# A change to a kernel

A Trainium2 kernel in Tile. Each change is traced through the code before it is run; then its result is given, and at the end why.

## The inputs

From the reference program:

~~~python
D_MODEL = 1024
BATCH = 1
SEQ = 1024
DEPTH = 1
N_META = 16
SSM_WIDTH = 1024
SSM_GROUP = 16
SSM_GROUPS = SSM_WIDTH // SSM_GROUP
SSM_STATE = 64
DT_MIN = 1e-3
DT_MAX = 1e-1
HGRN_WIDTH = 1024
HGRN_HEAD_DIM = 128
HGRN_HEADS = HGRN_WIDTH // HGRN_HEAD_DIM
HGRN_CHUNK = 16
D_FF = 2816
CONV_WIDTH = 3
EPS = 1e-6
IN_COLS = SSM_WIDTH + 4 * HGRN_WIDTH + 2 * D_MODEL
kernel_name = 'hybrid_s5_hgrn2_gated_merge_block'
_drawn_inputs = setup_inputs
def setup_inputs(seed: int = 0) -> dict:
    key = jax.random.key(seed)
    ks = jax.random.split(key, 24)
    f32 = jnp.float32
    def nrm(k, shape, scale):
        return jax.random.normal(k, shape, f32) * scale
    n_idx = jnp.arange(SSM_STATE, dtype=f32)
    return {
        'x': nrm(ks[0], (BATCH, SEQ, D_MODEL), 1.0),
        'meta_tokens': nrm(ks[1], (N_META, D_MODEL), 1.0),
        'mix_norm_g': 1.0 + nrm(ks[2], (DEPTH, D_MODEL), 0.02),
        'w_in': nrm(ks[3], (DEPTH, D_MODEL, IN_COLS), D_MODEL ** -0.5),
        'ssm_lambda_re': -0.5 + nrm(ks[4], (DEPTH, SSM_GROUPS, SSM_STATE), 0.01),
        'ssm_lambda_im': math.pi * n_idx + nrm(ks[5], (DEPTH, SSM_GROUPS, SSM_STATE), 0.01),
        'ssm_log_dt': jax.random.uniform(ks[6], (DEPTH, SSM_GROUPS), f32, math.log(DT_MIN), math.log(DT_MAX)),
        'ssm_b_re': nrm(ks[7], (DEPTH, SSM_GROUPS, SSM_STATE, SSM_GROUP), (2 * SSM_GROUP) ** -0.5),
        'ssm_b_im': nrm(ks[8], (DEPTH, SSM_GROUPS, SSM_STATE, SSM_GROUP), (2 * SSM_GROUP) ** -0.5),
        'ssm_c_re': nrm(ks[9], (DEPTH, SSM_GROUPS, SSM_GROUP, SSM_STATE), SSM_STATE ** -0.5),
        'ssm_c_im': nrm(ks[10], (DEPTH, SSM_GROUPS, SSM_GROUP, SSM_STATE), SSM_STATE ** -0.5),
        'ssm_d': nrm(ks[11], (DEPTH, SSM_WIDTH), 1.0),
        'ssm_w_glu': nrm(ks[12], (DEPTH, SSM_WIDTH, SSM_WIDTH), SSM_WIDTH ** -0.5),
        'w_ssm_proj': nrm(ks[13], (DEPTH, SSM_WIDTH, D_MODEL), SSM_WIDTH ** -0.5),
        'hgrn_lb_logits': nrm(ks[14], (DEPTH + 1, HGRN_WIDTH), 0.1),
        'hgrn_norm_g': 1.0 + nrm(ks[15], (DEPTH, HGRN_HEAD_DIM), 0.02),
        'w_hgrn_proj': nrm(ks[16], (DEPTH, HGRN_WIDTH, D_MODEL), HGRN_WIDTH ** -0.5),
        'w_out': nrm(ks[17], (DEPTH, D_MODEL, D_MODEL), D_MODEL ** -0.5),
        'ffn_norm_g': 1.0 + nrm(ks[18], (DEPTH, D_MODEL), 0.02),
        'w_up': nrm(ks[19], (DEPTH, D_MODEL, 2 * D_FF), D_MODEL ** -0.5),
        'conv_w': nrm(ks[20], (DEPTH, CONV_WIDTH, 2 * D_FF), CONV_WIDTH ** -0.5),
        'conv_b': nrm(ks[21], (DEPTH, 2 * D_FF), 0.01),
        'w_down': nrm(ks[22], (DEPTH, D_FF, D_MODEL), D_FF ** -0.5),
        'final_norm_g': 1.0 + nrm(ks[23], (D_MODEL,), 0.02),
    }
def setup_inputs(seed=0):
    import zlib
    import numpy as np
    out = dict(_drawn_inputs(seed))
    spreads = {}
    factors = {'mix_norm_g': 3.572,
     'ssm_lambda_re': 64.0,
     'ssm_lambda_im': 25.256,
     'ssm_log_dt': 25.84,
     'ssm_b_re': 36.152,
     'ssm_b_im': 35.768,
     'ssm_c_re': 35.968,
     'ssm_c_im': 35.872,
     'hgrn_norm_g': 8.0,
     'ffn_norm_g': 12.265,
     'conv_b': 23.195,
     'final_norm_g': 8.447}
    for name, (base, spread) in spreads.items():
        noise = np.random.default_rng([zlib.crc32(name.encode()), seed]).standard_normal(out[name].shape)
        drawn = base * np.exp(spread * noise) if base else spread * noise
        out[name] = __import__('jax').numpy.asarray(drawn.astype(out[name].dtype))
    for name, factor in factors.items():
        out[name] = (out[name] * factor).astype(out[name].dtype)
    return out
~~~

## The kernel

This version passes the check below. Parts that the changes do not touch are left out, as marked.

~~~python
import math
from contextlib import ExitStack
import concourse.bass as bass
import concourse.tile as tile
from concourse import mybir
from concourse.masks import make_identity
from concourse._compat import with_exitstack
F32 = mybir.dt.float32
F32R = mybir.dt.float32r
I32 = mybir.dt.int32
U8 = mybir.dt.uint8
BF16 = mybir.dt.bfloat16
AF = mybir.ActivationFunctionType
ALU = mybir.AluOpType
MUL, ADD, SUB, MAX, MIN = ALU.mult, ALU.add, ALU.subtract, ALU.max, ALU.min
DRAM = bass.MemoryType.DRAM
PSUM = bass.MemoryType.PSUM
P = 128
D = 1024
NK = D // P
NM = 16
NT = D + NM
T0 = 14
N1 = NT - T0
FF = 2816
NF = FF // P
EPS = 1e-6
TC = 8
NC = NT // TC
NTL = [(0, 344), (344, 344), (688, 352)]
N1L = [(0, 342), (342, 342), (684, 342)]
HB = 528
NPO = (0, 2, 4, 5)
NJ0 = 2
NHH = 12
KN = 640
NGATE = (3, 1, 1, 1, 1, 1, 1, 1, 6)
NWARM = 9
MAGIC = 12582912.0
# ... lines 40 to 49 left out
):
    nc = tc.nc
    WQ = nc.sync
    V, S, G, PE, SY = nc.vector, nc.scalar, nc.gpsimd, nc.tensor, nc.sync
    def tt(e, o, a, b, op):
        e.tensor_tensor(out=o, in0=a, in1=b, op=op)
    def ts(e, o, a, s1, op0, s2=None, op1=None):
        if op1 is None:
            e.tensor_scalar(out=o, in0=a, scalar1=s1, scalar2=None, op0=op0)
        else:
            e.tensor_scalar(out=o, in0=a, scalar1=s1, scalar2=s2, op0=op0, op1=op1)
    def stt(e, o, a, s, b, op0, op1):
        e.scalar_tensor_tensor(out=o, in0=a, scalar=s, in1=b, op0=op0, op1=op1)
    def act(o, i, f, **kw):
        S.activation(out=o, in_=i, func=f, **kw)
    def scan(o, a, b, init, op0, op1):
        V.tensor_tensor_scan(out=o, data0=a, data1=b, initial=init, op0=op0, op1=op1)
    def bc(ap, ax, shape):
        return ap.unsqueeze(ax).to_broadcast(shape)
    const = ctx.enter_context(tc.tile_pool(name="const", bufs=1))
    wpool = ctx.enter_context(tc.tile_pool(name="wpool", bufs=2))
    psums = [tc.alloc_tile_pool(name="psum1", bufs=1, space=PSUM)]
    dram = ctx.enter_context(tc.tile_pool(name="dram", bufs=1, space=DRAM))
    def cst(shape, name, dt=F32):
        return const.tile(shape, dt, name=name)
    def pj():
        return psums[-1].tile([P, 512], F32, tag="pj", name="pj", bufs=7 if len(psums) == 1 else 3)
    def sm():
        return psums[-1].tile([P, 512], F32, tag="sm", name="sm", bufs=1 if len(psums) == 1 else 5)
    phase1 = ExitStack()
    phase1.enter_context(tc.manual_schedule())
    ident = cst([P, P], "ident")
    make_identity(nc, ident)
    ones1 = cst([P, 1], "ones1")
    G.memset(ones1, 1.0)
    g1s, g2s = cst([P, NK], "g1s"), cst([P, NK], "g2s")
    SY.dma_start(g1s, g1)
    def rsqrt(y, v, t, h):
        ts(V, y.bitcast(I32), v.bitcast(I32), 1, ALU.logical_shift_right)
        ts(V, y.bitcast(I32), y.bitcast(I32), -1.0, MUL, float(0x5F3759DF), ADD)
        ts(V, h, v, -0.5, MUL)
        for _ in range(3):
            tt(V, t, y, y, MUL)
            tt(V, t, t, h, MUL)
            stt(V, y, t, 1.5, y, ADD, MUL)
    def token_rstd(acc, n, dst, pool):
        nt = (n + P - 1) // P
        last = n - (nt - 1) * P
        ps = sm()
        for i in range(nt):
            m = min(P, n - P * i)
            for j, a in enumerate(acc):
                PE.matmul(
                    ps[:m, i : i + 1], a[:, P * i : P * i + m], ones1, start=(j == 0), stop=(j == len(acc) - 1)
                )
        v, y, t, h = (pool.tile([P, 9], F32, name=f"tr{j}_{n}", tag=f"tr{j}") for j in range(4))
# ... lines 106 to 110 left out
        for b in range(0, n, 512):
            w = min(512, n - b)
            ps = sm()
            for i in range(b // P, (b + w + P - 1) // P):
                m = min(P, n - P * i)
                o = P * i - b
                PE.matmul(
                    ps[:, o : o + m], y[:m, i : i + 1].to_broadcast([m, P]), ident[:m, :m], start=True, stop=True
                )
            S.copy(out=dst[:, b : b + w], in_=ps[:, :w])
            yield
    def step(g, n=1):
        for _ in range(n):
            next(g, None)
    def load_raw(src):
        raw = wpool.tile([P, NK, P], F32, tag="wr", name="wr")
        WQ.dma_start(raw, src)
        return raw
    def load_w(src):
        return split_w(load_raw(src))
    def split_w(raw):
        hi = wpool.tile([P, NK, P], F32R, tag="wh", name="wh")
        lo = wpool.tile([P, NK, P], F32R, tag="wl", name="wl")
        S.copy(out=hi, in_=raw)
        tt(V, lo, raw, hi.bitcast(F32), SUB)
        return hi, lo
    def proj_tile(hl, ah, al, off, s, l):
        hi, lo = hl
        ps = pj()
        n = 0
        for k in range(NK):
            for w, x in ((hi, ah), (hi, al), (lo, ah)):
                PE.matmul(
                    ps[:, :l], w[:, k, :], x[:, k, off + s : off + s + l], start=(n == 0), stop=(n == 3 * NK - 1)
                )
                n += 1
        return ps[:, :l]
    def proj_steps(src, ah, al, off, tiles, evac):
        hl = load_w(src)
        for s, l in tiles:
            evac(proj_tile(hl, ah, al, off, s, l), s, l)
            yield
    def proj(*a):
        for _ in proj_steps(*a):
            pass
    slot_a = tc.alloc_tile_pool(name="slot_a", bufs=1, side="right")
    ah = slot_a.tile([P, NK, NT], F32R, name="ah")
    al = slot_a.tile([P, NK, NT], F32R, name="al")
    u_d = [dram.tile([P, TC, NC], F32, name=f"u_d{b}") for b in range(NK)]
    y_d = [dram.tile([P, TC, NC - 1], F32, name=f"y_d{b}") for b in range(NK)]
    yb_d = [dram.tile([P, N1], F32, name=f"yb_d{b}") for b in range(NK)]
    ga_d = [dram.tile([P, N1], F32, name=f"ga_d{b}") for b in range(2 * NK)]
    t_d = [dram.tile([P, 32, NC], F32, name=f"t_d{i}") for i in range(3)]
    ap_d = dram.tile([TC, 2, 64, 64], F32, name="ap_d")
    s5c = tc.alloc_tile_pool(name="s5c", bufs=1)
    XK = s5c.tile([P, 64, 9], F32, name="XK")
    YK = s5c.tile([P, 64, 9], F32, name="YK")
    X2 = s5c.tile([P, 64], F32, name="X2")
    Y2 = s5c.tile([P, 64], F32, name="Y2")
    r8 = s5c.tile([P, 64], F32, name="r8")
    mV = s5c.tile([P, HB], BF16, name="mV")
    mC = s5c.tile([P, HB], BF16, name="mC")
    mE = s5c.tile([P, HB], BF16, name="mE")
    cmask = s5c.tile([P, P], U8, name="cmask")
    lbs = s5c.tile([P, 2, NK], F32, name="lbs")
    c0 = s5c.tile([P, NK], F32, name="c0")
    c1 = s5c.tile([P, NK], F32, name="c1")
    hgh = s5c.tile([P, 1], F32, name="hgh")
    dds = s5c.tile([16, 64], F32, name="dds")
    p1 = tc.alloc_tile_pool(name="p1", bufs=1, side="right")
    p0 = tc.alloc_tile_pool(name="p0", bufs=1)
    accs = [p0.tile([P, NT], F32, name=f"acc{i}") for i in range(2)]
    rstd = p0.tile([P, NT], F32, name="rstd")
    def masks():
        for m, starts in ((mV, [(0, 32)]), (mC, []), (mE, [(31, 32)])):
            G.memset(m, 0.0)
            for a, st in starts:
                G.memset(m[:, 0:512].rearrange("p (a b) -> p a b", b=st)[:, :, a : a + 1], 1.0)
        G.memset(mV[:, 512:513], 1.0)
        G.memset(mV[:, 16:528].rearrange("p (a b) -> p a b", b=128)[:, :, 0:1], 1.0)
        G.memset(mC[:, 0:1], 1.0)
        G.memset(mC[:, 16:528].rearrange("p (a b) -> p a b", b=128)[:, :, 0:1], 1.0)
        G.memset(mE[:, 16:528].rearrange("p (a b) -> p a b", b=128)[:, :, 127:128], 1.0)
        G.memset(mE[:, 15:16], 1.0)
        cmf = p1.tile([P, P], F32, name="cmf")
        G.memset(cmf, 1.0)
        for r in range(4):
            R = slice(32 * r, 32 * r + 32)
            G.affine_select(
                out=cmf[R, 0:32], in_=cmf[R, 0:32], pattern=[[1, 32]], compare_op=ALU.is_ge, fill=0.0, base=0,
                channel_multiplier=-1,
            )
        V.tensor_copy(out=cmask, in_=cmf)
    def small_consts():
        SY.dma_start(lbs, lbl)
        SY.dma_start(hgh, hgn)
        SY.dma_start(dds, dd)
        yield
        ts(V, hgh, hgh, 0.5, MUL)
        df = p1.tile([P, NK], F32, name="lbdf")
        tt(V, df, lbs[:, 0, :], lbs[:, 1, :], SUB)
        act(df, df, AF.Tanh, scale=0.5)
        ts(V, df, df, 0.5, MUL, 0.5, ADD)
        ts(V, c0, df, 0.5, MUL, 0.5, ADD)
        ts(V, c1, df, -0.5, MUL, 0.5, ADD)
    def cmul(e, orr, oi, ar, ai, br, bi, t1, t2):
        tt(e, t1, ar, br, MUL)
        tt(e, t2, ai, bi, MUL)
        tt(e, orr, t1, t2, SUB)
        tt(e, t1, ar, bi, MUL)
        tt(e, t2, ai, br, MUL)
        tt(e, oi, t1, t2, ADD)
    def s5_params():
        W = 160
        def pt(name):
            return p1.tile([P, W], F32, name=name)
        EP = p1.tile([P, 8, 2, 32], F32, name="EP")
        lr, li, dt = pt("lr"), pt("li"), pt("dt")
        SY.dma_start(lr, lre)
        SY.dma_start(li, lim)
        SY.dma_start(dt, ldt)
        yield
        n, r, q = pt("pn"), pt("pr"), pt("pq")
        def exp_(o, x):
            ts(V, x, x, -87.0, MAX, 88.0, MIN)
            ts(V, n, x, LOG2E, MUL, MAGIC, ADD)
            ts(V, n, n, -MAGIC, ADD)
            stt(V, r, n, -LN2H, x, MUL, ADD)
            stt(V, r, n, -LN2L, r, MUL, ADD)
            cs = [1.0 / math.factorial(i) for i in range(8)]
            ts(V, q, r, cs[7], MUL)
            for i in range(6, 0, -1):
                stt(V, q, q, cs[i], r, ADD, MUL)
            ts(V, q, q, 1.0, ADD)
            ts(V, r.bitcast(I32), n, 127.0, ADD, 8388608.0, MUL)
            tt(V, o, q, r, MUL)
        exp_(dt, dt)
        yield
        mag, th = pt("mag"), pt("th")
        tt(V, mag, lr, dt, MUL)
        exp_(mag, mag)
        yield
        tt(V, th, li, dt, MUL)
        ts(V, n, th, 1.0 / (2 * math.pi), MUL, MAGIC, ADD)
        ts(V, n, n, -MAGIC, ADD)
        for c in (PI2A, PI2B, PI2C):
            stt(V, th, n, -c, th, MUL, ADD)
        ts(V, th, th, 0.5, MUL)
        h2, sn, cs = pt("h2"), pt("sn"), pt("cs")
        tt(V, h2, th, th, MUL)
        sc = [(-1.0) ** i / math.factorial(2 * i + 1) for i in range(7)]
        cc = [(-1.0) ** i / math.factorial(2 * i) for i in range(8)]
        ts(V, sn, h2, sc[6], MUL)
        for i in range(5, 0, -1):
            stt(V, sn, sn, sc[i], h2, ADD, MUL)
        stt(V, sn, sn, 1.0, th, ADD, MUL)
        yield
        ts(V, cs, h2, cc[7], MUL)
# ... lines 269 to 275 left out
        yield
        L2, L1, L3 = slice(0, 64), slice(64, 128), slice(128, 160)
        e = [(cs[:, L3], sn[:, L3])]
        w1, w2 = h2[:, 0:32], h2[:, 32:64]
        for i in range(10):
            c, s = e[-1]
            if i < 2:
                nx = p1.tile([P, 2, 32], F32, name=f"ex{i}")
# ... lines 284 to 302 left out
        pw = p1.tile([P, 2, 9, W], F32, name="pw")
        t1 = p1.tile([P, 4, W], F32, name="pt1")
        t2 = p1.tile([P, 4, W], F32, name="pt2")
# ... lines 306 to 310 left out
        for m in (1, 2, 4):
            br = bc(pw[:, 0, m, :], 1, [P, m, W])
            bi = bc(pw[:, 1, m, :], 1, [P, m, W])
            cmul(
                V, pw[:, 0, m + 1 : 2 * m + 1, :], pw[:, 1, m + 1 : 2 * m + 1, :], pw[:, 0, 1 : m + 1, :],
# ... lines 316 to 322 left out
        V.reciprocal(out=den, in_=den)
# ... lines 324 to 334 left out
        LO, HI = slice(0, 64), slice(64, 128)
        pg = [pw[:, ri, :, L2].rearrange("p k g -> p g k") for ri in range(2)]
        V.tensor_copy(out=XK[LO], in_=pg[0][LO])
# ... lines 338 to 340 left out
        V.tensor_copy(out=X2[LO], in_=cre[LO, L2])
        V.tensor_copy(out=X2[HI], in_=cim[HI, L2])
        ts(V, Y2[LO], cim[LO, L2], -1.0, MUL)
        V.tensor_copy(out=Y2[HI], in_=cre[HI, L2])
# ... lines 345 to 348 left out
        apw = p1.tile([64, 2, TC, 64], F32, name="apw")
        t3, t4 = (t[LO].rearrange("p a b -> p (a b)")[:, 0 : TC * 64].rearrange("p (a b) -> p a b", a=TC) for t in (t1, t2))
        cmul(
            V, apw[:, 0], apw[:, 1], pw[LO, 0, 0:TC, L1], pw[LO, 1, 0:TC, L1], bc(cre[LO, L1], 1, [64, TC, 64]),
            bc(cim[LO, L1], 1, [64, TC, 64]), t3, t4,
        )
        for j in range(TC):
            SY.dma_start(ap_d[j].rearrange("r g p -> g r p"), apw[:, :, TC - 1 - j, :])
    def s5_tables(EP, a, e):
        tC = tb.tile([P, 16, NC], F32, name=f"tC{a}")
        tS = tb.tile([P, 16, NC], F32, name=f"tS{a}")
        t1 = tb.tile([P, 16, 32], F32, name=f"t1{a}")
        t2 = tb.tile([P, 16, 32], F32, name=f"t2{a}")
        cols = slice(16 * a, 16 * a + 16)
        e.memset(tC[:, :, 0:1], 1.0)
        e.memset(tS[:, :, 0:1], 0.0)
# ... lines 365 to 385 left out
    def by_j(t):
        return t.rearrange("p (c j) -> p c j", j=TC)
    uts = [p1.tile([P, TC, NC], F32, tag="ut", name="ut", bufs=3) for _ in range(2)]
    def part(ut, s, l):
        return ut.rearrange("p j c -> p c j")[:, s // TC : (s + l) // TC, :]
    warm = accs[1][:, 0:256].bitcast(BF16)
    V.memset(accs[1][:, 0:256], 0.0)
    wps = sm()
    for i in range(NWARM):
        PE.matmul(wps, warm[:, 0:P], warm, start=True, stop=True)
    def w3(pool, n):
        return [pool.tile([P, NK, P], d, tag=t, name=t, bufs=n) for t, d in (("wr", F32), ("wh", F32R), ("wl", F32R))]
    def banks():
        return [pj() for _ in NTL]
    w01 = [w3(p0, 1), w3(wpool, 2)]
    pss = [banks(), banks()]
    xrs = [p0.tile([P, NT], F32, name=f"xr{k}") for k in range(NK)]
    def chunk(w3_, pst, k):
        raw, hi, lo = w3_
        for n, (w, x) in enumerate(((hi, ah), (lo, ah), (hi, al))):
            for ps, (s, l) in zip(pst, NTL):
                PE.matmul(
                    ps[:, :l], w[:, k, :], x[:, k, s : s + l], start=(k == 0 and n == 0), stop=(k == NK - 1 and n == 2)
                )
    def b01(i, k):
        chunk(w01[i], pss[i], k)
    def evac_u(ut, pst):
        for ps, (s, l) in zip(pst, NTL):
            S.copy(out=part(ut, s, l), in_=by_j(ps[:, :l]))
    def split_into(w3_):
        raw, hi, lo = w3_
        S.copy(out=hi, in_=raw)
        tt(V, lo, raw, hi.bitcast(F32), SUB)
    def square(k):
        on_pool = k in (0, 2, 4)
        a = accs[0 if on_pool else 1]
        d = a if k < 2 else p0.tile([P, NT], F32, tag="sq", name="sq", bufs=2)
        if on_pool:
            tt(G, d, xrs[k], xrs[k], MUL)
        else:
            act(d, xrs[k], AF.Square)
        if k > 1:
            tt(G if on_pool else V, a, a, d, ADD)
    def x_cols(k):
        return NTL if k < 2 else [(0, NT)]
    consts = small_consts()
    masks()
    for k in range(NK):
        for i, (raw, hi, lo) in enumerate(w01):
            if k % 2 == i:
                c = slice(k - i, k - i + 2)
                WQ.dma_start(raw[:, c, :], wi[i][:, c, :])
        xr = xrs[k]
# ... lines 439 to 444 left out
    for k in range(NK):
        for i, (raw, hi, lo) in enumerate(w01):
            if k % 2 == i:
                c = slice(k - i, k - i + 2)
                S.copy(out=hi[:, c, :], in_=raw[:, c, :])
                tt(V, lo[:, c, :], raw[:, c, :], hi[:, c, :].bitcast(F32), SUB)
        for s, l in x_cols(k):
            e = slice(s, s + l)
            act(ah[:, k, e], xrs[k][:, e], AF.Copy, scale=g1s[:, k : k + 1])
            stt(V, al[:, k, e], xrs[k][:, e], g1s[:, k : k + 1], ah[:, k, e].bitcast(F32), MUL, SUB)
# ... lines 455 to 471 left out
    def scale_out(i):
        u0 = uts[i].rearrange("p j c -> p c j")
        tt(V, u0, u0, by_j(rstd), MUL)
        SY.dma_start(u_d[i], uts[i])
    def renorm(k):
        S.copy(out=ah[:, k, :], in_=xrs[k])
        tt(V, al[:, k, :], xrs[k], ah[:, k, :].bitcast(F32), SUB)
    ps23 = [banks(), banks()]
# ... lines 480 to 492 left out
    for i in (2, 3):
        uts.append(p1.tile([P, TC, NC], F32, tag="ut", name="ut", bufs=3))
# ... lines 495 to 500 left out
    def u_tile(b, ut, s, l):
        S.copy(out=part(ut, s, l), in_=by_j(proj_tile(hl, ah, al, 0, s, l)))
    hpa = tc.alloc_tile_pool(name="hpa", bufs=1, reuse_waits="tile")
    tb = tc.alloc_tile_pool(name="tb", bufs=1, side="right")
    step(consts)
    for b in range(4, NK):
        if b > 4:
            hl = load_w(wi[b])
        ut = p1.tile([P, TC, NC], F32, tag="ut", name="ut", bufs=3)
# ... lines 510 to 516 left out
    def full(h, name):
        return hps[h % 2].tile([P, NT + 1], F32, tag="hf", name=name, bufs=4)
    def half(name):
        return hps[1].tile([P, HB], F32, tag="hh", name=name, bufs=NHH)
    def ev_copy(dst):
        def f(ps, s, l):
            S.copy(out=dst[:, s : s + l], in_=ps)
        return f
    def ev_tanh(dst):
        def f(ps, s, l):
            act(dst[:, s : s + l], ps, AF.Tanh, scale=0.5)
        return f
    def hgrn_proj_in(h, st):
        vT, f, q, gt = (full(h, n) for n in ("vT", "f", "q", "gt"))
        st.extend((q, f, vT, gt))
        def ev_silu(ps, s, l):
            th = hpa.tile([P, 342], F32, tag="hs", name="th", bufs=3)
            act(th, ps, AF.Tanh, scale=0.5)
            S.copy(out=gt[:, s : s + l], in_=ps)
            stt(V, gt[:, s : s + l], th, 1.0, gt[:, s : s + l], ADD, MUL)
        yield from proj_steps(wi[24 + h], ah, al, 0, NTL, ev_copy(vT))
        yield from proj_steps(wi[16 + h], ah, al, 0, NTL, ev_tanh(f))
        G.memset(f[:, NT : NT + 1], 0.0)
        act(f[:, 0:NT], f[:, 0:NT], AF.Identity, scale=c1[:, h : h + 1], bias=c0[:, h : h + 1])
        yield from proj_steps(wi[8 + h], ah, al, T0, N1L, ev_copy(q))
        yield from proj_steps(wi[32 + h], ah, al, T0, N1L, ev_silu)
    def chunks(ap):
        return ap.rearrange("p (n b) -> p n b", n=4)
    def o_norm(po, n, m, gt, cols, carry_o0=None):
        ss = hps[1].tile([P, 4], F32, tag="n0", name="ss", bufs=2)
# ... lines 547 to 549 left out
        y, t, hh = (hps[1].tile([P, 4], F32, tag=f"n{j}", name=f"n{j}", bufs=2) for j in (1, 2, 3))
        ts(V, ss[:m, :n], ss[:m, :n], 1.0 / P, MUL, EPS, ADD)
        rsqrt(y[:m, :n], ss[:m, :n], t[:m, :n], hh[:m, :n])
        on = half("on")
        tt(
            V, on[:m, : n * P].rearrange("p (n b) -> p n b", n=n), po[:m, : n * P].rearrange("p (n b) -> p n b", n=n),
            bc(y[:m, :n], 2, [m, n, P]), MUL,
        )
        def fin():
            pb = sm()
            for i in range(n):
                PE.transpose(pb[:, i * m : (i + 1) * m], on[:m, i * P : (i + 1) * P], ident[:m, :m])
            g = gt[:, cols : cols + n * m]
            stt(V, g, pb[:, : n * m], hgh, g, MUL, MUL)
        return fin
    def hgrn_mix(h, hh, carry, q, f, vT, gt):
        if True:
            x0 = 512 * hh
            fx = f[:, x0 : x0 + HB]
            k, Vp, Wp, Cp = half("k"), half("V"), half("W"), half("C")
# ... lines 570 to 573 left out
            vtok = half("vtok")
            pv = sm()
            for n in range(4):
                PE.transpose(pv[:, n * P : (n + 1) * P], vT[:, x0 + 16 + n * P : x0 + 16 + (n + 1) * P], ident)
            S.copy(out=vtok[:, 0:512], in_=pv)
            yield
            q4 = q[:, x0 + 2 : x0 + 514].rearrange("p (a b) -> p a b", b=32)
            V4 = Vp[:, 16:528].rearrange("p (a b) -> p a b", b=32)
            W4 = Wp[:, 16:528].rearrange("p (a b) -> p a b", b=32)
            Rt, Qb, ko = half("R"), half("Qb"), half("ko")
            R4 = Rt[:, 0:512].rearrange("p (a b) -> p a b", b=32)
            Q4 = Qb[:, 0:512].rearrange("p (a b) -> p a b", b=32)
            V.reciprocal(out=R4[:, :, 0:16], in_=W4[:, :, 0:16])
            V.reciprocal(out=R4[:, :, 16:32], in_=V4[:, :, 16:32])
            K6 = Kb[:, 0 : 4 * KN].rearrange("p (n i w) -> p n i w", n=4, w=160)
            def by32(ap):
                return ap.rearrange("p (n i w) -> p n i w", n=4, w=32)
            tt(V, K6[:, :, :, 0:32], by32(k[:, 0:512]), by32(Wp[:, 0:512]), MUL)
            K4 = Kb[:, 16 : 16 + 4 * KN].rearrange("p (n e) -> p n e", n=4)
            V3 = chunks(Vp[:, 16:528])
            for i in (1, 2, 3):
                w = 32 * i - 16
                tt(
                    V, K4[:, :, 128 * i : 128 * i + w], K4[:, :, 128 * (i - 1) : 128 * (i - 1) + w],
                    V3[:, :, 32 * i + 15 : 32 * i + 16].to_broadcast([P, 4, w]), MUL,
                )
            ko3 = chunks(ko[:, 0:512])
            tt(
                V, ko3[:, :, 0:112], K4[:, :, 384 : 384 + 112], V3[:, :, 127:128].to_broadcast([P, 4, 112]), MUL,
            )
            tt(V, ko3[:, :, 112:128], chunks(k[:, 16:528])[:, :, 112:128], chunks(Wp[:, 16:528])[:, :, 112:128], MUL)
            yield
            tt(V, K6[:, :, :, 32:48], by32(k[:, 16:528])[:, :, :, 16:32], by32(Rt[:, 0:512])[:, :, :, 16:32], MUL)
            tt(V, Q4[:, :, 0:16], q4[:, :, 0:16], R4[:, :, 0:16], MUL)
            tt(V, Q4[:, :, 16:32], q4[:, :, 16:32], V4[:, :, 16:32], MUL)
            pk = sm()
            nn = 4 if hh == 0 else 3
            for n in range(nn):
                PE.transpose(pk[:, n * P : (n + 1) * P], ko[:, n * P : (n + 1) * P], ident)
            kot = half("kot")
            S.copy(out=kot[:, : nn * P], in_=pk[:, : nn * P])
            if hh == 0:
                m0 = hps[1].tile([P, 4], F32, tag="m0", name="m0", bufs=1)
                V.reciprocal(out=m0[:, 0:2], in_=Wp[:, 14:16])
                tt(V, m0[:, 2:4], m0[:, 0:2], q[:, 0:2], MUL)
                p0 = sm()
                PE.transpose(p0[:16, 0:P], vT[:, 0:16], ident)
                PE.transpose(p0[:16, P : 2 * P], Kb[:, 0:16], ident)
                PE.matmul(p0[:16, 2 * P : 2 * P + 2], Kb[:, 0:16], m0[:, 2:4], start=True, stop=True)
                vk0 = hps[1].tile([16, 2 * P], F32, tag="vk0", name="vk0", bufs=1)
                S.copy(out=vk0, in_=p0[:16, 0 : 2 * P])
                s0 = hps[1].tile([16, 2], F32, tag="s0", name="s0", bufs=1)
                tt(V, s0, p0[:16, 2 * P : 2 * P + 2], m16, MUL)
                po0 = sm()
                PE.matmul(po0[:, P : 2 * P], vk0[:, P : 2 * P], vk0[:, 0:P], start=True, stop=True)
                PE.matmul(po0[:2, 0:P], s0, vk0[:, 0:P], start=True, stop=True)
            yield
            pp = sm()
            for n in range(nn):
                PE.matmul(
                    pp[:, n * P : (n + 1) * P], kot[:, n * P : (n + 1) * P], vtok[:, n * P : (n + 1) * P], start=True,
                    stop=True,
                )
            St = half("St")
            if hh == 0:
                S.copy(out=St[:, 0:P], in_=po0[:, P : 2 * P])
                o_norm(po0, 1, 2, gt, 0)()
            else:
                V.tensor_copy(out=St[:, 0:P], in_=carry)
            for n in range(nn):
                dst = carry if n == 3 else St[:, (n + 1) * P : (n + 2) * P]
                x = 16 + n * P + 127
                stt(V, dst, St[:, n * P : (n + 1) * P], Cp[:, x : x + 1], pp[:, n * P : (n + 1) * P], MUL, ADD)
            tt(V, Cp[:, 16:528], Cp[:, 16:528], q[:, x0 + 2 : x0 + 514], MUL)
            psc = sm()
            for n in range(4):
                for i in range(4):
                    e = 16 + KN * n + 128 * i
                    m = 32 * (i + 1)
                    PE.matmul(
                        psc[:m, n * P + 32 * i : n * P + 32 * i + 32], Kb[:, e : e + m],
                        Qb[:, n * P + 32 * i : n * P + 32 * i + 32], start=True, stop=True,
                    )
            sT = sTs[hh]
            for r in range(4):
                R = slice(32 * r, 32 * r + 32)
                w = P - 32 * r
                V.copy_predicated(
                    out=sT[R, :, 32 * r : P], mask=bc(cmask[R, 0:w], 1, [32, 4, w]),
                    data=psc[R, :].rearrange("p (n b) -> p n b", n=4)[:, :, 32 * r : P],
                )
            yield
            po = sm()
            for n in range(4):
                c = slice(n * P, (n + 1) * P)
                PE.matmul(po[:, c], sT[:, n, :], vtok[:, c], start=True, stop=False)
                PE.matmul(po[:, c], Cp[:, 16 + n * P : 16 + (n + 1) * P], St[:, c], start=False, stop=True)
            fin = o_norm(po, 4, P, gt, 2 + x0)
            yield
            fin()
        if hh == 1:
            SY.dma_start(yb_d[h], gt[:, 0:N1])
    def s5_half(hb):
        b, gs = hb // 2, hb % 2
        g0 = 8 * b + 4 * gs
        c0_ = 64 * gs
        Ct = sp.tile([P, 4, NC], F32, tag="ct", name="Ct")
        St = sp.tile([P, 4, NC], F32, tag="st", name="St")
        rows = slice(64 * gs, 64 * gs + 64)
        for dst, i, r in ((Ct, 0, 0), (Ct, 0, 64), (St, 1, 0), (St, 2, 64)):
            SY.dma_start(dst[r : r + 64], t_d[i][rows, 4 * b : 4 * b + 4, :])
        U = sp.tile([P, 4, NC], F32, tag="run", name="U", bufs=4)
        for g in range(4):
            SY.dma_start(U[:, g, :], u_d[b][c0_ + 16 * g : c0_ + 16 * g + 16].rearrange("h j c -> j h c"))
        Av = sp.tile([P, 2, 256], F32, tag="pt", name="Av", bufs=3)
        Bv = sp.tile([P, 2, 256], F32, tag="pt", name="Bv", bufs=3)
        for ri in range(2):
            SY.dma_start(
                Av[:, ri, :], ap_d[:, ri, g0 : g0 + 4, :].rearrange("j g p -> j (g p)").unsqueeze(1).to_broadcast([TC, 16, 256])
            )
            SY.dma_start(
                Bv[:, ri, :],
                bj[ri, :, g0 : g0 + 4, :].rearrange("h g p -> h (g p)").unsqueeze(0).to_broadcast([TC, 16, 256]),
            )
        W = sp.tile([P, 4, 2, 64], F32, tag="w", name="W")
        t1 = sp.tile([P, 4, 64], F32, tag="ptmp", name="t1", bufs=2)
        t2 = sp.tile([P, 4, 64], F32, tag="ptmp", name="t2", bufs=2)
        A = [Av[:, ri, :].rearrange("p (g x) -> p g x", g=4) for ri in range(2)]
        B = [Bv[:, ri, :].rearrange("p (g x) -> p g x", g=4) for ri in range(2)]
        cmul(V, W[:, :, 0, :], W[:, :, 1, :], A[0], A[1], B[0], B[1], t1, t2)
        bl = sp.tile([P, 2, 4, 16], F32, tag="bl", name="bl")
        cl = sp.tile([P, 2, 4, 16], F32, tag="cl", name="cl")
        SY.dma_start(bl, bp[:, :, g0 : g0 + 4, :])
        SY.dma_start(cl, cp[:, :, g0 : g0 + 4, :])
        Vk = sp.tile([P, 4, 9, 16], F32, tag="vk", name="Vk")
        vt = sp.tile([P, 4, 9, 16], F32, tag="pt", name="vt", bufs=3)
        gg = slice(g0, g0 + 4)
        sh = [P, 4, 9, 16]
        tt(V, Vk, cl[:, 0].unsqueeze(2).to_broadcast(sh), XK[:, gg, :].unsqueeze(3).to_broadcast(sh), MUL)
        tt(V, vt, cl[:, 1].unsqueeze(2).to_broadcast(sh), YK[:, gg, :].unsqueeze(3).to_broadcast(sh), MUL)
        tt(V, Vk, Vk, vt, ADD)
        sh = [P, 4, 16]
        tt(V, bl[:, 0], bl[:, 0], X2[:, gg].unsqueeze(2).to_broadcast(sh), MUL)
        tt(V, bl[:, 1], bl[:, 1], Y2[:, gg].unsqueeze(2).to_broadcast(sh), MUL)
        tt(V, bl[:, 0], bl[:, 0], bl[:, 1], ADD)
        yield
        pk = sm()
        for g in range(4):
            PE.matmul(
                pk[:16, g * P : (g + 1) * P], bl[:, 0, g, :], Vk[:, g, 0:8, :].rearrange("p k h -> p (k h)"), start=True,
                stop=True,
            )
        kt = sp.tile([16, 4, P], F32, tag="pt", name="kt", bufs=3)
        S.copy(out=kt, in_=pk[:16, :].rearrange("p (g x) -> p g x", g=4))
        di = sp.tile([16, 4, 16], F32, tag="di", name="di")
        tt(V, di, bc(ident[:16, :16], 1, [16, 4, 16]), dds[:, g0 : g0 + 4].unsqueeze(2).to_broadcast([16, 4, 16]), MUL)
        tt(V, kt[:, :, 0:16], kt[:, :, 0:16], di, ADD)
        KT = KTs[0]
        for j in range(TC):
            SY.dma_start(KT[16 * j : 16 * j + 16, :, 16 * j : P], kt[:, :, 0 : P - 16 * j])
        yield
        w = sp.tile([P, 4, NC], F32, tag="run", name="w", bufs=4)
        for a in range(2):
            pw_ = sm()
            for g in (2 * a, 2 * a + 1):
                PE.matmul(
                    pw_[:, (g - 2 * a) * NC : (g - 2 * a + 1) * NC], W[:, g].rearrange("p r x -> p (r x)"), U[:, g, :],
                    start=True, stop=True,
                )
            S.copy(out=w[:, 2 * a : 2 * a + 2, :], in_=pw_[:, : 2 * NC].rearrange("p (g c) -> p g c", g=2))
        x = sp.tile([P, 4, NC], F32, tag="run", name="x", bufs=4)
        def swap(o, i):
            SY.dma_start(o[0:64], i[64:128])
            SY.dma_start(o[64:128], i[0:64])
        ws = sp.tile([P, 4, NC], F32, tag="run", name="ws", bufs=4)
        swap(ws, w)
        yield
        tt(V, x, w, Ct, MUL)
        tt(V, ws, ws, St, MUL)
        tt(V, x, x, ws, ADD)
        for g in range(4):
            scan(x[:, g, :], r8[:, g0 + g : g0 + g + 1].to_broadcast([P, NC]), x[:, g, :], 0.0, MUL, ADD)
        swap(ws, x)
        yield
        tt(V, w, x, Ct, MUL)
        tt(V, ws, ws, St, MUL)
        tt(V, w, w, ws, SUB)
        yield
        yo = sp.tile([P, 4, NC - 1], F32, tag="yo", name="yo")
        for a in range(2):
            py = sm()
            for g in (2 * a, 2 * a + 1):
                o = py[:, (g - 2 * a) * (NC - 1) : (g - 2 * a + 1) * (NC - 1)]
                PE.matmul(o, KT[:, g, :], U[:, g, 1:NC], start=True, stop=False)
                PE.matmul(
                    o, Vk[:, g, 1:9, :].rearrange("p k h -> p (k h)"), w[:, g, 0 : NC - 1], start=False, stop=True
                )
            act(
                yo[:, 2 * a : 2 * a + 2, :], py[:, : 2 * (NC - 1)].rearrange("p (g c) -> p g c", g=2),
                AF.Gelu_apprx_tanh,
            )
        for g in range(4):
            SY.dma_start(y_d[b][c0_ + 16 * g : c0_ + 16 * g + 16].rearrange("h t c -> t h c"), yo[:, g, :])
    m16 = cst([16, 2], "m16")
    G.memset(m16, 1.0)
    G.affine_select(
        out=m16, in_=m16, pattern=[[1, 2]], compare_op=ALU.is_ge, fill=0.0, base=T0, channel_multiplier=-1
    )
    def ga_steps(m):
        def ev(ps, s, l):
            g = hpa.tile([P, 342], F32, tag="hs", name="ga", bufs=3)
            act(g, ps, AF.Tanh, scale=0.5)
            SY.dma_start(ga_d[m][:, s : s + l], g)
        yield from proj_steps(wi[40 + m], ah, al, T0, N1L, ev)
    gates = iter(range(2 * NK))
    def gate_steps(n):
        for _ in range(n):
            yield from ga_steps(next(gates))
    def main_steps(h, st):
        if h < NK:
            yield from hgrn_proj_in(h, st)
        yield from gate_steps(NGATE[h])
    MIX0 = {0: 1, 1: 1, 2: 1, 3: 1, 5: 1, 6: 1}
    MIX1 = {4: 1, 5: 1, 7: 1, 8: 1, 10: 1, 11: 1}
    S5A = {0: 1, 2: 1, 3: 1, 4: 1, 5: 1, 6: 1}
    S5B = {8: 1, 9: 1, 10: 1, 11: 1, 12: 1, 13: 1}
    prev = []
    for _ in main_steps(0, prev):
        step(params)
        step(tabs[1])
    step(params, 99)
    step(tabs[1], 99)
    tb.release()
    p1.release()
    psums.pop().release()
    psums.append(None)
    psums.append(tc.alloc_tile_pool(name="psum2", bufs=1, space=PSUM, reuse_waits="tile"))
    sp = tc.alloc_tile_pool(name="sp", bufs=1, reuse_waits="tile")
    hp = tc.alloc_tile_pool(name="hp", bufs=1, reuse_waits="tile")
    hps.append(hp)
    Kb = hp.tile([P, 16 + 4 * KN], F32, name="Kb")
    sTs = [hp.tile([P, 4, P], F32, name=f"sT{i}") for i in range(2)]
    KTs = [sp.tile([P, 4, P], F32, name=f"KT{i}") for i in range(1)]
    for t in sTs + KTs:
        G.memset(t, 0.0)
    for h in range(1, NK + 1):
        st = []
        carry = hp.tile([P, P], F32, tag="carry", name="carry", bufs=2)
        fill = [
            (hgrn_mix(h - 1, 0, carry, *prev), MIX0), (hgrn_mix(h - 1, 1, carry, *prev), MIX1),
            (s5_half(2 * h - 2), S5A), (s5_half(2 * h - 1), S5B),
        ]
        for u, _ in enumerate(main_steps(h, st)):
            for g, when in fill:
                step(g, when.get(u, 0))
        for g, _ in fill:
            step(g, 99)
        prev = st
    hp.release()
    sp.release()
    hpa.release()
    s5c.release()
    t3 = tc.alloc_tile_pool(name="t3", reuse_waits="tile", bufs=4, side="right")
    slot_b = tc.alloc_tile_pool(name="slot_b", reuse_waits="tile", bufs=1)
    bh = slot_b.tile([P, NK, N1], F32R, name="bh")
    bl_ = slot_b.tile([P, NK, N1], F32R, name="bl_")
    slot_c = tc.alloc_tile_pool(name="slot_c", reuse_waits="tile", bufs=1)
    mc = slot_c.tile([P, NK, N1], F32, name="mc")
    def tmp(name):
        return t3.tile([P, TC * (NC - 1)], F32, tag="t3", name=name)
    for m in range(NK):
        SY.dma_start(mc[:, m, :], ga_d[NK + m])
        yr = tmp("yr")
        SY.dma_start(yr[:, 0:N1], yb_d[m])
        S.copy(out=bh[:, m, :], in_=yr[:, 0:N1])
        tt(V, bl_[:, m, :], yr[:, 0:N1], bh[:, m, :].bitcast(F32), SUB)
    def ynat(t):
        v = t.rearrange("p (t c) -> p c t", t=TC)
        return [(slice(0, 2), v[:, 0, 6:8]), (slice(2, N1), v[:, 1 : NC - 1, :])]
    def nat(ap, sl):
        a = ap[:, sl]
        return a if sl.start == 0 else a.rearrange("p (c t) -> p c t", t=TC)
    for m in range(NK):
        def ev_hp(ps, s, l, m=m):
            stt(V, mc[:, m, s : s + l], mc[:, m, s : s + l], 1.0, ps, ADD, MUL)
        proj(whgrn[m], bh, bl_, 0, N1L, ev_hp)
        yr = tmp("yr")
        SY.dma_start(yr, y_d[m].rearrange("p t c -> p (t c)"))
        for sl, v in ynat(yr):
            S.copy(out=nat(ah[:, m, 0:N1], sl), in_=v)
            tt(V, nat(al[:, m, 0:N1], sl), v, nat(ah[:, m, 0:N1], sl).bitcast(F32), SUB)
    for m in range(NK):
        th = tmp("th")
        yr = tmp("yr")
        SY.dma_start(yr, y_d[m].rearrange("p t c -> p (t c)"))
        def ev_glu(ps, s, l, th=th):
            act(th[:, s : s + l], ps, AF.Tanh, scale=0.5)
        proj(wglu[m], ah, al, 0, N1L, ev_glu)
        for sl, v in ynat(yr):
            stt(V, nat(th, slice(sl.start, sl.stop)), nat(th, sl), 1.0, v, ADD, MUL)
        act(bh[:, m, :], th[:, 0:N1], AF.Copy, scale=0.5)
        stt(V, bl_[:, m, :], th[:, 0:N1], 0.5, bh[:, m, :].bitcast(F32), MUL, SUB)
    for m in range(NK):
        ga = tmp("ga")
        SY.dma_start(ga[:, 0:N1], ga_d[m])
        def ev_sp(ps, s, l, ga=ga):
            stt(V, ga[:, s : s + l], ga[:, s : s + l], 1.0, ps, ADD, MUL)
        proj(wssm[m], bh, bl_, 0, N1L, ev_sp)
        tt(G, ga[:, 0:N1], ga[:, 0:N1], mc[:, m, :], ADD)
        act(ah[:, m, 0:N1], ga[:, 0:N1], AF.Copy, scale=0.5)
        stt(V, al[:, m, 0:N1], ga[:, 0:N1], 0.5, ah[:, m, 0:N1].bitcast(F32), MUL, SUB)
    slot_c.release()
    slot_h = tc.alloc_tile_pool(name="slot_h", reuse_waits="tile", bufs=1)
    ht = slot_h.tile([P, NK, D], F32, name="ht")
    rs2 = slot_h.tile([P, N1], F32, name="rs2")
    SY.dma_start(g2s, g2)
    acc = rs2
    for m in range(NK):
        xr = tmp("xr")
        SY.dma_start(xr[:, 0:N1], xt[m * P : (m + 1) * P, T0:NT])
        def ev_o(ps, s, l, xr=xr):
            tt(V, xr[:, s : s + l], xr[:, s : s + l], ps, ADD)
# ... lines 896 to 904 left out
        for a in range(2):
            pt_ = sm()
            for i in range(4):
                c = 2 + (4 * a + i) * P
                PE.transpose(pt_[:, i * P : (i + 1) * P], xr[:, c : c + P], ident)
            S.copy(
                out=ht[:, 4 * a : 4 * a + 4, m * P : (m + 1) * P], in_=pt_.rearrange("p (n b) -> p n b", n=4)
            )
# ... lines 913 to 915 left out
    fp = tc.alloc_tile_pool(name="fp", reuse_waits="tile", bufs=1, side="right")
    cws = fp.tile([P, 3, 2 * NF], F32, name="cws")
    cbs = fp.tile([P, 2 * NF], F32, name="cbs")
    epst = fp.tile([P, 1], F32, name="epst")
    G.memset(epst, EPS)
    gfb = fp.tile([P, D], F32, name="gfb")
# ... lines 922 to 924 left out
    def up(j, cuts=(slice(0, D),)):
        pre = fp.tile([P, N1], F32, tag="pre", name="pre", bufs=2)
        def ev_up(ps, s, l):
            tt(V, pre[:, s : s + l], ps, rs2[:, s : s + l], MUL)
# ... lines 929 to 931 left out
        u = fp.tile([P, D], F32, tag="u", name="u", bufs=4)
# ... lines 933 to 938 left out
    NP = NF // 2
    HALVES = (slice(0, D // 2), slice(D // 2, D))
    def final(i):
        ss, y, t, v = (fp.tile([P, 1], F32, tag=f"f{q}", name=f"f{q}", bufs=4) for q in range(4))
        jk = fp.tile([P, N1], F32, tag="pre", name="jk", bufs=2)
        o = fp.tile([P, D], F32, tag="u", name="o", bufs=4)
# ... lines 945 to 950 left out
        V.reciprocal(out=y, in_=y)
# ... lines 952 to 956 left out
        if i in NPO:
            act(o, o, AF.Copy, scale=y)
            SY.dma_start(rows, o)
            return
        for c in (slice(0, D),) if i < NK - 1 else HALVES:
            stt(V, o[:, c], ht[:, i, c], y, gfb[:, c], MUL, MUL)
            SY.dma_start(rows[:, c], o[:, c])
    for part in range(NP):
        acts, wds = [], []
        for j in (2 * part, 2 * part + 1):
            u1 = up(j)
            th = fp.tile([P, D], F32, tag="u", name="th", bufs=4)
            act(th, u1, AF.Tanh, scale=0.5)
            stt(V, u1, th, 1.0, u1, ADD, MUL)
            cuts = HALVES if j == NF - 1 else (slice(0, D),)
            u2 = up(NF + j, cuts)
            xh = fp.tile([P, D], F32R, tag="xh", name="xh", bufs=3)
            xl = fp.tile([P, D], F32R, tag="xl", name="xl", bufs=3)
# ... lines 975 to 979 left out
            wr = fp.tile([P, D], F32, tag="dr", name="dr", bufs=2)
            WQ.dma_start(wr, wdn[j])
            wh = fp.tile([P, D], F32R, tag="dh", name="dh", bufs=2)
            wl = fp.tile([P, D], F32R, tag="dl", name="dl", bufs=2)
            S.copy(out=wh, in_=wr)
            tt(V, wl, wr, wh.bitcast(F32), SUB)
            wds.append((wh, wl))
        def down(i, hf, ps, js):
            c = slice(512 * hf, 512 * hf + 512)
            for j in js:
                (xh, xl), (wh, wl) = acts[j], wds[j]
                for n, (a, w) in enumerate(((xh, wh), (xh, wl), (xl, wh))):
                    PE.matmul(
                        ps, a[:, i * P : (i + 1) * P], w[:, c], start=(j == 0 and n == 0), stop=(j == 1 and n == 2)
                    )
        def fold(i, hf, ps):
            c = slice(512 * hf, 512 * hf + 512)
            tt(V, ht[:, i, c], ht[:, i, c], ps, ADD)
        if part < NP - 1:
            for i in range(NK):
                for hf in range(2):
                    ps = sm()
                    down(i, hf, ps, (0, 1))
                    fold(i, hf, ps)
        else:
            with tc.manual_schedule():
                fins = []
                for i0, n in ((0, NJ0),) + tuple((i, 1) for i in range(NJ0, NK)):
                    grp = [(i, hf, pj() if hf else sm()) for i in range(i0, i0 + n) for hf in range(2)]
                    for g in grp:
                        down(*g, (0,))
# ... lines 1011 to 1026 left out
    def wt(w):
        k, n = w.shape
        return np.ascontiguousarray(w.reshape(k // 128, 128, n // 128, 128).transpose(2, 1, 0, 3))
    def col(v):
        return np.ascontiguousarray(v.reshape(-1, 128).T)
# ... lines 1032 to 1048 left out
    def stack(l):
        l2 = np.concatenate([l.T, l.T], axis=0)
        l1 = np.concatenate([l, l], axis=0)
        l3 = l.reshape(8, 2, 4, 64).transpose(1, 3, 0, 2).reshape(128, 32)
        return np.ascontiguousarray(np.concatenate([l2, l1, l3], axis=1))
# ... lines 1054 to 1057 left out
    def dup(r, m):
        s = np.stack([r, m], axis=1)
        return np.ascontiguousarray(np.concatenate([s, s], axis=0))
# ... lines 1061 to 1064 left out
def kernel(**inputs):
# ... lines 1066 to 1072 left out
    for name, a in _layout(inputs).items():
        arrays[f"in_{name}_dram"] = a
        args.append(nc.dram_tensor(f"in_{name}_dram", a.shape, _mybir.dt.from_np(a.dtype), kind="ExternalInput").ap())
    args.append(nc.dram_tensor("out_0_dram", (D, D), F32, kind="ExternalOutput").ap())
    with _tile.TileContext(nc, schedule_with_timeline_sim=True) as tc:
        block_kernel(tc, *args)
    r = _run(nc, [arrays], core_ids=[0])
    return r.results[0]["out_0_dram"].reshape(1, D, D)
~~~

## The check

Each version is built for the chip and then run in the instruction-level simulator with its race detector on. The run must end, and the outputs must be finite and agree with the reference within bounds. A version can fail by a data race, a semaphore race, a deadlock, NaN or inf, wrong values, a read of memory that it has not written, or a refusal by the build. The simulator fills memory that was never written with NaN and refuses most reads of bytes that still belong to an earlier tile. Tile gives a tile its slot at its first write; tiles of one tag take their slots in the order in which the code first writes them, while other ready work may be reordered; a deadlock over slots is found when the kernel is built.

## Change 1, to the kernel above

~~~diff
--- before.py
+++ after.py
@@ -194,12 +194,9 @@
         G.memset(mE[:, 15:16], 1.0)
         cmf = p1.tile([P, P], F32, name="cmf")
         G.memset(cmf, 1.0)
-        for r in range(4):
-            R = slice(32 * r, 32 * r + 32)
-            G.affine_select(
-                out=cmf[R, 0:32], in_=cmf[R, 0:32], pattern=[[1, 32]], compare_op=ALU.is_ge, fill=0.0, base=0,
-                channel_multiplier=-1,
-            )
+        G.affine_select(
+            out=cmf, in_=cmf, pattern=[[-1, P]], compare_op=ALU.is_ge, fill=0.0, base=0, channel_multiplier=1
+        )
         V.tensor_copy(out=cmask, in_=cmf)
     def small_consts():
         SY.dma_start(lbs, lbl)
@@ -649,19 +646,19 @@
             for n in range(4):
                 for i in range(4):
                     e = 16 + KN * n + 128 * i
+                    q0 = n * P + 32 * i
                     m = 32 * (i + 1)
                     PE.matmul(
-                        psc[:m, n * P + 32 * i : n * P + 32 * i + 32], Kb[:, e : e + m],
-                        Qb[:, n * P + 32 * i : n * P + 32 * i + 32], start=True, stop=True,
+                        psc[32 * i : m, n * P : n * P + m], Qb[:, q0 : q0 + 32], Kb[:, e : e + m], start=True, stop=True
                     )
-            sT = sTs[hh]
-            for r in range(4):
-                R = slice(32 * r, 32 * r + 32)
-                w = P - 32 * r
-                V.copy_predicated(
-                    out=sT[R, :, 32 * r : P], mask=bc(cmask[R, 0:w], 1, [32, 4, w]),
-                    data=psc[R, :].rearrange("p (n b) -> p n b", n=4)[:, :, 32 * r : P],
-                )
+            sS = sTs[hh]
+            V.copy_predicated(out=sS, mask=bc(cmask, 1, [P, 4, P]), data=chunks(psc))
+            yield
+            pT = sm()
+            for n in range(4):
+                PE.transpose(pT[:, n * P : (n + 1) * P], sS[:, n, :], ident)
+            sT = Rt[:, 0:512].rearrange("p (n b) -> p n b", n=4)
+            S.copy(out=sT, in_=chunks(pT))
             yield
             po = sm()
             for n in range(4):
@@ -793,8 +790,8 @@
         if h < NK:
             yield from hgrn_proj_in(h, st)
         yield from gate_steps(NGATE[h])
-    MIX0 = {0: 1, 1: 1, 2: 1, 3: 1, 5: 1, 6: 1}
-    MIX1 = {4: 1, 5: 1, 7: 1, 8: 1, 10: 1, 11: 1}
+    MIX0 = {0: 1, 1: 1, 2: 1, 3: 1, 4: 1, 5: 1, 6: 1}
+    MIX1 = {4: 1, 5: 1, 7: 1, 8: 1, 9: 1, 10: 1, 11: 1}
     S5A = {0: 1, 2: 1, 3: 1, 4: 1, 5: 1, 6: 1}
     S5B = {8: 1, 9: 1, 10: 1, 11: 1, 12: 1, 13: 1}
     prev = []
~~~

### Trace

1. The diff, in order.
 - `masks()`: four `affine_select` calls on `cmf[R, 0:32]` become one over all of `cmf` [128,128], with pattern step -1 and channel multiplier 1. `cmask` (U8) is copied from it.
 - Scores: the matmul operands are swapped. The output moves from `psc[:m, 32 columns]` to `psc[32 * i : m, n * P : n * P + m]`.
 - Masked copy: four `copy_predicated` calls over trimmed ranges become one over `sS`, with mask `bc(cmask, 1, [P, 4, P])` and data `chunks(psc)`.
 - Added: a `yield`, a tile `pT` (tag `sm`, one bank), four transposes, and an `S.copy` into `Rt[:, 0:512]`, now called `sT`.
 - `MIX0` gains key 4 and `MIX1` gains key 9.

2. Mask. The kept condition is p - c >= 0, so `cmask[p, c]` is 1 for c <= p. Rows of the new `psc` are queries and columns are keys, so a causal mask needs key <= query. p=0 keeps column 0, p=40 keeps 0..40, and p=127 keeps everything. `G.memset(cmf, 1.0)` fills the whole tile first. The printed lines use `cmask` only in this copy. The mask is right.

3. Score operands. `Qb[:, q0 : q0 + 32]` is stationary (K=128, M=32), and `Kb[:, e : e + m]` is moving with N=m.
 - n=0, i=0: e=16, m=32, output `psc[0:32, 0:32]`.
 - n=0, i=1: e=144, m=64, output `psc[32:64, 0:64]`.
 - n=1, i=2: e=16+640+256=912, m=96, output `psc[64:96, 128:224]`.
 - n=3, i=3: e=16+1920+384=2320, m=128, output `psc[96:128, 384:512]`.
 `Kb` has 16+2560=2576 columns and the last read ends at 2448, so it stays inside. Output starts are 0/32/64/96; the Trainium skill's tensor engine page allows those as column tile starts. Each output lies in one bank.

4. Does `start=True` in one quadrant hurt another group? Every group is a single matmul with start and stop, so nothing accumulates. Cleared bits leave data alone, and the column ranges of one quadrant are disjoint over n (0..127, 128..255 and so on). That closes.

5. Which bytes of `psc` are written? For each n:
 - rows 0..31: columns 0..31 of 128
 - rows 32..63: columns 0..63
 - rows 64..95: columns 0..95
 - rows 96..127: columns 0..127
 Not written: rows 0..31 columns 32..127, rows 32..63 columns 64..127, rows 64..95 columns 96..127, in each of the four chunks. No other line writes `psc` between `psc = sm()` and the copy.

6. What does the copy read? `data=chunks(psc)` is `psc` as [128, 4, 128], all 512 columns on all 128 partitions. On partition 0 the access names columns 32..127 of chunk 0, which step 5 found unwritten. The operand therefore covers bytes that this tile never received.

7. Does the mask close this? It prevents the selected value from reaching `sS`: for p=0, c=32 the mask is 0, so `sS` keeps the zero from `G.memset(t, 0.0)`. Values would thus be unharmed even if those bytes held NaN. The mask is data, however. The data operand's access pattern still streams every element, and the skill gives no form in which a predicate shortens a read. The check concerns reading bytes, not using them.

8. How did the removed code stand here? For r=0 it read rows 0..31, columns 0..127; its matmuls i=0..3 all covered rows 0..31. For r=1 it read rows 32..63, columns 32..127, written by i=1..3. For r=3 it read rows 96..127, columns 96..127, written by i=3. Every element in `[:, :, 32 * r : P]` had a writer. Those slices were what kept the read inside written data, and they leave with the hunk.

9. Who owns the unwritten bytes? The `sm` tag in psum2 has 5 banks. Before the first `psc`, hh=0 takes `pv`, `pk`, `p0`, `po0`, `pp`, besides tiles taken by `s5_half` and `o_norm`. So `psc` is at least the sixth `sm` tile and lands on a used bank. `pv`, for one, filled all 512 columns on 128 partitions. The unwritten parts of `psc` then still belong to an earlier tile. If a bank had been only partly filled, the rest would be unwritten memory or psum1 leftovers; the class is the same.

10. Remaining places: `Rt`. Its last old readers are the `K6[..., 32:48]` multiply and the two Q4 products through `R4`, all before `pk`. The new `S.copy` writes 512 columns and `po` reads `sT[:, n, :]`; Tile orders the overwrite after those VectorE reads. `sT` is now keys by queries after the transpose, which is what `PE.matmul(po[:, c], sT[:, n, :], ...)` needs.

11. Does the longer life of `Rt` jam the `hh` tag (12 slots)? At u=4 mix 1 opens with k, V, W, C, vtok while `Cp`, `vtok`, `St` and now `Rt` of mix 0 wait for `po`. That is 9 tiles, apart from the omitted lines. Mix 1's own `R` comes in a later segment at u=5, after mix 0's `po` in code order. No cycle shows.

12. `pT` takes one of the `sm` banks and its only reader is the `S.copy` right behind the transposes; `psc` is freed by the predicated copy. The fp32 transposes have matching in and out dtypes. The printed body has six yields, thus seven segments, and `MIX0` and `MIX1` now have seven keys each; `step(g, 99)` drains any rest.

13. `sTs` keeps its upper triangle at zero, since each predicated write touches only c <= p. The next head rewrites the same lower triangle, ordered after the transposes that read it.

14. Weighing: mask, orientation, slots and reuse of `Rt` all hold. The finding is in steps 5 to 9: in the first `hgrn_mix`, `copy_predicated` reads `psc` regions that no matmul of this tile wrote and that still hold an earlier tile's data. It does not depend on the schedule. Values would come out right, so some chance of passing remains if masked-off elements are not counted as read. The forecast is a refused read at that copy.

Verdict before the run: it reads memory that it has not written, or goes out of bounds (chance of passing: 22 in 100).

### Result

The version read memory that it had not written, or went out of bounds.

~~~text
RuntimeError: Attempt to read data for psum tensor sm_2314 (id: 62) accessed memory that's potentially conflicting with
  - pj_498 (line 76, id: 17)
  - pj_1447 (line 76, id: 31)
  - pj_1858 (line 76, id: 45)
~~~

## Trying a fix

Steps 5 to 9 found it. The message names no instruction; `sm_2314` is the `psc` of `copy_predicated`, and `pj_498`, `pj_1447`, `pj_1858` (`pj()`, line 76) are step 9's psum1 leftovers. Each 32-row slice must read only its written columns, `0:32 * (r + 1)`.

~~~diff
--- before.py
+++ after.py
@@ -653,5 +653,10 @@
                     )
             sS = sTs[hh]
-            V.copy_predicated(out=sS, mask=bc(cmask, 1, [P, 4, P]), data=chunks(psc))
+            for r in range(4):
+                R = slice(32 * r, 32 * r + 32)
+                w = 32 * r + 32
+                V.copy_predicated(
+                    out=sS[R, :, 0:w], mask=bc(cmask[R, 0:w], 1, [32, 4, w]), data=chunks(psc[R, :])[:, :, 0:w]
+                )
             yield
             pT = sm()
~~~

For r = 0 to 3 the copy reads 32, 64, 96 and 128 columns of each chunk, exactly what the four matmuls of that quadrant wrote. The skipped columns lie above the diagonal and stay zero in `sS`, so the transposes read only written data. No tile is added. The remaining risk is a later fault hidden by this stop, in the transposed scores or in the reuse of `Rt`; both recount as sound. Chance of passing: 91 in 100.

The patched version passed the check.

The run confirms that the refused read was the masked copy's read of `psc`; the patched version was not run on a chip. The patch cures the fault: each 32-row slice reads just the columns its matmuls wrote. It gives up the single whole-tile `copy_predicated`, back to four, and keeps the swapped operands, the one `affine_select`, the transposes and both added keys. That the `pj` tiles are `psum1` leftovers is likely, not shown.

## Why change 1 failed

The rule comes from the stated check: the simulator refuses most reads of bytes that still belong to an earlier tile. The two runs show that the data operand counts whole. Before the change, the slices `32 * r : P` kept each read inside what the matmuls had written.

By the code, masked-off elements leave the zeros in `sS`, as the original masked copy also required, so a chip would likely lose nothing; only the checker objects (not run).

The trace in hindsight. Steps 5 to 8 decided it. Step 10 is false in "the two Q4 products through `R4`": only `Q4[:, :, 0:16]` uses `R4`; `Q4[:, :, 16:32]` uses `V4`. Its conclusion stands, since the readers still precede the overwrite. Step 9 offered `pv` as the earlier owner; the message names only `pj` tiles, which fits its alternative, "psum1 leftovers". Its count of at least a sixth `sm` tile holds. The result settles the doubt in step 14 whether masked-off elements count as read: they do. Step 11 set aside omitted lines; the patched version was built and ran to its end, so no deadlock over slots arose.

To carry over. When a masked copy is widened from trimmed slices to a whole PSUM tile, list which elements the matmuls write; the checker counts the whole data operand as read, whatever the mask holds.
